# Two-layer transformer with two attention branches, gated convolution and feed-forward

A Trainium2 kernel in raw Bass, and a series of changes to it. Each change is traced through the code, then its result is given.

Each engine has its own program over the same stages; `passes` turns a stage's trips into a loop followed by a last trip, and `wait` computes a semaphore value from the trip and the stage's counts. The sync engine loads weight blocks, which are split into `w_hi` and `w_lo`, and in `steps` the tensor engine forms each product from three matmuls of high and low parts. In `attention` the tensor engine writes scores to PSUM, the vector engine masks them and takes the negated maximum, and the scalar engine exponentiates into `probs` and sums into `rsum`. The vector engine then multiplies by `rinv`, and the tensor engine transposes `probs` and multiplies by the values. The result of each head pair goes to one plane of `br_hi` (scalar engine) and `br_lo` (vector engine), which the merge stages read.

## The inputs

The reference program's inputs, by name, type and shape:

~~~text
x: float32 [1, 512, 1024]
c: float32 [1, 1024]
ctx: float32 [1, 256, 1024]
c_ctx: float32 [1024]
w_ada: float32 [2, 1024, 6144]
b_ada: float32 [2, 6144]
norm1_g: float32 [2, 1024]
norm2_g: float32 [2, 1024]
w_in: float32 [2, 1024, 6912]
b_gate: float32 [2, 3072]
na_rpb: float32 [2, 8, 15, 31]
sw_sink: float32 [2, 8]
conv_w: float32 [2, 3, 512]
w_br_a: float32 [2, 512, 1024]
w_br_b: float32 [2, 512, 1024]
w_br_c: float32 [2, 512, 1024]
w_o: float32 [2, 1024, 1024]
w_ffn_up: float32 [2, 1024, 5632]
w_ffn_down: float32 [2, 2816, 1024]
final_norm_g: float32 [1024]
~~~

## The kernel

This version passes the check below. Parts that the changes do not touch are left out, as marked.

~~~python
from contextlib import ExitStack
import concourse.bass as bass
from concourse import mybir
F32 = mybir.dt.float32
F32R = mybir.dt.float32r
ALU = mybir.AluOpType
ACT = mybir.ActivationFunctionType
AX = mybir.AxisListType
P = 128
D_MODEL = 1024
KC = D_MODEL // P
SEQ = 512
CTX = 256
TALL = SEQ + CTX
DEPTH = 2
GRID_W = 64
ROWS = SEQ // GRID_W
HD = 64
NA_HEADS = 8
WIN_ROWS, WIN_COLS = 8, 16
RPB = (2 * WIN_ROWS - 1) * (2 * WIN_COLS - 1)
RPB_W = 2 * WIN_COLS - 1
SW_HEADS = 8
PAIRS = 4
ADA_W = 256
ADA_FIRST = 2 * D_MODEL // ADA_W
BR = 512
D_FF = 2816
HALF_FF = D_FF // P // 2
EPS = 1e-6
ROPE_THETA = 10000.0
NEG = -1e30
QSCALE = HD ** -0.5
RPB_PAD = 8
SEG = (WIN_ROWS - 1) * RPB_W + 32
CT_QA, CT_KA, CT_VA, CT_QB, CT_KB, CT_VB, CT_X, CT_GB, CT_GC, CT_ZG = 0, 4, 8, 12, 16, 17, 18, 22, 26, 30
# ... lines 37 to 49 left out
    def pos(self, tag):
        return self.tags.index(tag)
PRIMED = dict(ada_rows_copied=1, ada_cols_done=1, ada_cols_added=1, sq_added=2, bias_done=1, masked=1, o_lo=1,
              gate_ready=1, mix_done=1, mixed=1, u_done=1, c_done=1, x_updated=2, silu_done=1, act_done=1,
              h_lo_done=2, c_lo=1, act_lo=1)
def attention_tiles(kind, layer):
# ... lines 56 to 65 left out
    return tiles
def chunk_groups(tile):
    _, _, width, band, _ = tile
    cols = [(v, BAND_END - width - BAND0 + P * n) for n, v in enumerate(band)]
    cols += [(4, BAND_END - BAND0), (5, BAND_END - BAND0 + P)]
    return [cols[n:n + 2] for n in range(0, len(cols), 2)]
# ... lines 72 to 128 left out
def build(nc, x, c, ctx, c_ctx, w_ada, b_ada, norm1_g, norm2_g, w_in, b_gate, rpb, sw_sink, conv_w,
# ... lines 130 to 144 left out
    with stack:
        def sb(where, name, shape, dt=F32):
            return where.enter_context(nc.sbuf_tensor(name, shape, dt))
        def sem(name):
            return stack.enter_context(nc.semaphore(name))
# ... lines 150 to 223 left out
        with ExitStack() as r:
            r.enter_context(nc.sbuf_tensor("under_y", [P, 3 * TALL], F32))
            y_fm = sb(r, "y_fm", [P, KC, SEQ])
            y_tok = sb(r, "y_tok", [P, 2, D_MODEL])
        psum = stack.enter_context(nc.psum_tensor("psum", [P, 8 * 512], F32))
        def bank(n, width=512):
            return psum[:, 512 * n:512 * n + width]
# ... lines 231 to 253 left out
        CONSTS = 3 + DEPTH * 9 + 4
        WI = w_in.rearrange("l (kc p) (ct f) -> l ct p kc f", p=P, f=P)
        WI64 = w_in.rearrange("l (kc p) (ct f) -> l ct p kc f", p=P, f=HD)
        WADA = w_ada.rearrange("l (kc p) (g f) -> l g p kc f", p=P, f=ADA_W)
        WBR = {"A": w_br_a.rearrange("l (kc p) (d f) -> l d p kc f", p=P, f=P),
               "B": w_br_b.rearrange("l (e kc p) (d f) -> l d e p kc f", e=2, p=HD, f=P),
               "C": w_br_c.rearrange("l (kc p) (d f) -> l d p kc f", p=P, f=P)}
        WO = w_o.rearrange("l (kc p) (d f) -> l d p kc f", p=P, f=P)
        WUP = w_up.rearrange("l (kc p) (ct f) -> l ct p kc f", p=P, f=P)
        WDN = w_down.rearrange("l (kc p) (d f) -> l d p kc f", p=P, f=P)
# ... lines 264 to 320 left out
        def passes(eng, st, body, first=0):
            for i in range(first):
                body(i)
            if st.trips > first + 1:
                with eng.Fori(first, st.trips - 1) as i:
                    body(i)
            body(st.trips - 1)
        def at(st, name, i, k):
            return i * st.counts[name] + (st.base.get(name, 0) + k)
        def wait(eng, st, name, i, k=None):
            v = at(st, name, i, st.counts[name] if k is None else k)
            if not (isinstance(v, int) and v <= 0):
                eng.wait_ge(s[name], v)
# ... lines 334 to 343 left out
        def h_ready(st):
            return lambda eng, kc: wait(eng, st, "h_lo_done", kc // 2, kc % 2 + 1)
        def wait_before(eng, st, name, i):
            if name in st.counts:
# ... lines 348 to 353 left out
        def wait_total(eng, st, name):
            v = st.base.get(name, 0)
            if v > 0:
                eng.wait_ge(s[name], v)
        def segs(width):
            return [(0, 0, SEQ)] + ([(1, SEQ, TALL)] if width == TALL else [])
        def width_of(l):
            return TALL if l == 0 else SEQ
        def perm(ap):
            return ap.rearrange("p (r c) -> p c r", c=GRID_W)
        def grid(ap):
            return ap.rearrange("p (c r) -> p c r", r=ROWS)
        def chunk(t, i, k, n=2):
            if isinstance(i, int):
                return t[:, n * i + k, :]
            return t[:, :, :].rearrange("p (c k) t -> p c k t", k=n)[:, i, k, :]
        def x_chunk(i, k, n):
            return chunk(x_t, i, k, n)
        def pair_of(st, i):
            return PAIRS - 1 if st.name in ("Az", "Bz") else i
        def tile_of(t, i):
            return t[:, i, :]
        pair = tile_of
        def ada_col(l, e, piece, i, k):
            return ada[:, l, e, KC * piece:KC * piece + KC].rearrange("p (c k) -> p c k", k=2)[:, i, k:k + 1]
        def mod_col(which, e, i, k):
            return a_mod[:, which, e, :].rearrange("p (c k) -> p c k", k=2)[:, i, k:k + 1]
        def vec_col(l, first, i):
            if isinstance(i, int):
                return vec[:, l, first + i:first + i + 1]
            return vec[:, l, first:P].rearrange("p (a b) -> p a b", b=1)[:, i, :]
        def sink_col(l, e, i):
            return sink[:, l, 4 * e:4 * e + 4].rearrange("p (a b) -> p a b", b=1)[:, i, :]
        def rpb_runs(i, e):
            seg = rpb_seg[:, :, :].rearrange("p (i e) w -> p i e w", e=2)[:, i, e, :]
            return bass.AP(seg.tensor, seg.offset, [list(seg.ap[0]), [1, 32], [RPB_W, ROWS]])
        def score_base(kind, e):
            return 768 + 512 * e if kind == "A" else 1024 * (1 + e)
        def turn_bank(kind, g):
            return (6, 4 if kind == "A" else 0)[g % 2]
        def out_bank(kind, n):
            return (7, 5 if kind == "A" else 1)[n % 2]
        def q_pieces_a(dst, width, b):
            out_ = [(grid(dst[:, 0:SEQ]), perm(bank(b)))]
            return out_ + ([(dst[:, SEQ:TALL], bank(b + 1, CTX))] if width == TALL else [])
        def k_pieces_a(dst):
            src = perm(bank(2))
            return [(grid(dst[:, 64:64 + SEQ]), src), (grid(dst[:, 0:64]), src[:, 56:64, :]),
                    (grid(dst[:, 576:640]), src[:, 0:8, :]), (dst[:, 640:640 + CTX], bank(3, CTX))]
        def v_pieces_a():
            src = perm(bank(0))
            return [(grid(v_fm_a[:, 64:SEQ]), src[:, 0:56, :]), (grid(v_fm_a[:, 0:64]), src[:, 56:64, :]),
                    (v_fm_a[:, SEQ:TALL], bank(1, CTX))]
        def out_pieces(dst, kind, i, n, q0):
            pieces = []
            for e in range(2):
                part = slice(HD * e, HD * e + HD)
                src = bank(out_bank(kind, n))[part, P * e:P * e + P]
                d = dst[part, i, :]
                if kind == "A" and q0 < SEQ:
                    c0 = q0 // ROWS
                    pieces.append((perm(d[:, 0:SEQ])[:, c0:c0 + P // ROWS, :], grid(src)))
                else:
                    pieces.append((d[:, q0:q0 + P], src))
            return pieces
        block = stack.enter_context(nc.Block())
        @block.sync
        def _(sp):
            def const(dst, src):
                sp.dma_start(dst, src).then_inc(s_const, 16)
            const(tok[:, 0:4, :], x.rearrange("b (t p) d -> p (b t) d", p=P))
            const(tok[:, 4:6, :], ctx.rearrange("b (t p) d -> p (b t) d", p=P))
# ... lines 426 to 443 left out
            def load(blk):
# ... lines 445 to 448 left out
                if not (isinstance(last, int) and last < 0):
                    sp.wait_ge(s_whi, last + 1)
                    wait_lo(sp, last)
                for dst, src in block_source(st, i, k):
                    sp.dma_start(dst, src).then_inc(s_load[st.slots[k]], 16)
            first = stage_of["ada", 0]
            load(block_at(first, 0, 0))
            load(block_at(first, 0, 1))
            for st in stages:
                def body(i, st=st):
                    for k in range(st.per):
                        load(block_at(st, i, k + 2))
                if st.per:
                    passes(sp, st, body)
                if st.name == "A0":
                    wait_total(sp, st, "masked")
                    wait(sp, stage_of["norm1", st.layer], "h_lo_done", 0, 1)
                    for h in range(NA_HEADS):
                        off = RPB_PAD + (st.layer * NA_HEADS + h) * RPB - 8
                        src = bass.AP(rpb.tensor, off, [[1, P // ROWS], [RPB_W, ROWS], [1, SEG]])
                        sp.dma_start(rpb_back[:, h, :], src).then_inc(s_rpb, 16)
            for t in range(SEQ // P):
                sp.wait_ge(s_ytok, t + 1)
                sp.dma_start(out[0, t * P:(t + 1) * P, :], y_tok[:, t % 2, :]).then_inc(s_out[t % 2], 16)
            for n in range(2):
                sp.wait_ge(s_out[n], 16 * (SEQ // P // 2))
        @block.gpsimd
        def _(pool):
            prime(pool, "bias_done", "sq_added")
            pool.sem_inc(s_wlo, by_vector)
            pool.memset(eps[:], EPS)
            pool.memset(ones[:], 1.0).then_inc(s_ones, 1)
# ... lines 481 to 483 left out
            def add_squares(st, i, n):
                for k in range(n):
                    wait(pool, st, "sq_ready", i, k + 1)
                    wait(pool, st, "sq_added", i, k)
                    w = TALL if st.name == "load" else width_of(st.layer)
                    pool.tensor_tensor(ssum[:, 0:w], ssum[:, 0:w], sq[:, k % 2, 0:w], ALU.add)\
                        .then_inc(s["sq_added"], 1)
# ... lines 491 to 501 left out
                                   ALU.subtract).then_inc(s_wlo, 1)
            new_sum(1)
            number = 1
            for st in stages:
                if st.name == "out" or (st.name == "down1"):
                    number += 1
                    if st.name == "out":
                        wait(pool, stage_of["split", st.layer], "h_lo_done", 3)
                    else:
                        wait(pool, stage_of["up1", st.layer], "act_lo", HALF_FF - 1)
                    new_sum(number)
                if st.name == "load":
                    add_squares(st, 0, 8)
                def body(i, st=st):
                    if st.name in ("A", "Az"):
                        wait(pool, st, "masked", i, 0)
                        for v in range(3):
                            for e in range(2):
                                run = rpb_runs(pair_of(st, i), e)
                                ins = pool.tensor_tensor(
                                    bias[:, v, e, :].rearrange("p (b r) -> p b r", r=8), run,
                                    mask_a[:, v, :].rearrange("p (b r) -> p b r", r=8), ALU.add)
                        ins.then_inc(s["bias_done"], 1)
                    for k in range(st.per):
                        split_lo(block_at(st, i, k + 2))
                    if st.name in ("out", "down1"):
                        add_squares(st, i, 2)
                if st.per or st.name == "Az":
                    passes(pool, st, body)
                if st.name == "A0":
                    pool.wait_ge(s_const, 16 * CONSTS)
                    pool.wait_ge(s_rpb, 16 * NA_HEADS * (st.layer + 1))
                    back = rpb_back[:, :, :]
                    pool.tensor_copy(rpb_seg[:, :, :],
# ... lines 536 to 539 left out
        def _(pe):
            def steps(st, i, k, dst, rhs_hi, rhs_lo, nk, width, first=True, last=True, kc0=0, ready=None):
                b = block_at(st, i, k)[3]
                pe.wait_ge(s_whi, b + 1)
                wait_lo(pe, b)
                slot = st.slots[k]
                for kc in range(nk):
# ... lines 547 to 549 left out
                    for n, (w, r) in enumerate(((w_hi, rhs_hi), (w_hi, rhs_lo), (w_lo, rhs_hi))):
                        for _, t0, t1 in segs(width):
                            ins = pe.matmul(psum[:, dst * 512 + t0:dst * 512 + t1], w[:, slot, cols],
                                            r[:, kc0 + kc, t0:t1], start=first and kc == 0 and n == 0,
                                            stop=last and kc == nk - 1 and n == 2)
# ... lines 555 to 602 left out
            wait(pe, ld, "x_cols_copied", 0)
            pe.wait_ge(s_vec, DEPTH)
            def stage_ada(st):
                pe.wait_ge(s_cond, 4)
# ... lines 607 to 633 left out
            def attention(st, kind, i, ahead=None, tail=None):
                tiles = attention_tiles(kind, st.layer)
                N = len(tiles)
                def scores(n):
                    q0, k0, width, _, _ = tiles[n]
                    for e in range(2):
                        base = score_base(kind, e)
                        rows_ = slice(HD * e, HD * e + HD)
                        if n > 0:
                            wait(pe, st, "exp_done", i, 2 * (n - 1) + e + 1)
                        for first, keys, count in ((BAND_END - width, k0, width), (BAND_END, 640, CTX)):
                            for m, (q, kk) in enumerate(((q_hi, k_hi), (q_hi, k_lo), (q_lo, k_hi))):
                                if count:
                                    ins = pe.matmul(psum[:, base + first:base + first + count],
                                                    q[rows_, q0:q0 + P], kk[rows_, keys:keys + count],
                                                    start=m == 0, stop=m == 2)
                        ins.then_inc(s["scores_done"], 1)
                def fill(part, count):
                    for _ in range(count if part else 0):
                        next(part, None)
                share = [KC * (n + 1) // (N - 1) - KC * n // (N - 1) for n in range(N - 1)][::-1] + [0]
                if kind == "A":
                    wait_before(pe, st, "q_lo", i)
                    wait_before(pe, st, "k_lo", i)
                else:
                    wait(pe, st, "q_lo", i)
                scores(0)
                if kind == "A":
                    values_turn(st, i, v_fm_a, 0)
                g0 = 0
                for n, tile in enumerate(tiles):
                    if n + 1 < N:
                        scores(n + 1)
                    groups = chunk_groups(tile)
                    if n == 0 and kind == "A":
                        wait(pe, st, "v_lo", i)
                    if n == 0:
                        fill(ahead, 1)
                    wait(pe, st, "p_done", i, 2 * n + 2)
                    def turn(g):
                        gg = g0 + g
                        if gg >= 2:
                            wait(pe, st, "pt_lo", i, gg - 1)
                        for m, (_, col) in enumerate(groups[g]):
                            for e in range(2):
                                ins = pe.transpose(
                                    bank(turn_bank(kind, gg))[:, (2 * m + e) * P:(2 * m + e + 1) * P],
                                    probs[:, n % 2, e, col:col + P], ident[:])
                        ins.then_inc(s["pt_done"], 1)
                    def values(g):
                        gg = g0 + g
                        wait(pe, st, "pt_lo", i, gg + 1)
                        if g == 0:
                            wait(pe, st, "o_lo", i, max(n - 1, 0))
                        for m, (v, _) in enumerate(groups[g]):
                            cols = slice(2 * m * P, 2 * m * P + 2 * P)
                            for w, (vv, pp) in enumerate(((v_hi, pt_hi), (v_hi, pt_lo), (v_lo, pt_hi))):
                                ins = pe.matmul(bank(out_bank(kind, n), 2 * P), vv[:, v * P:(v + 1) * P],
                                                pp[:, gg % 2, cols],
                                                start=g == 0 and m == 0 and w == 0,
                                                stop=g == len(groups) - 1 and m == len(groups[g]) - 1 and w == 2)
                        if g == len(groups) - 1:
                            ins.then_inc(s["o_done"], 1)
                    turn(0)
                    for g in range(len(groups)):
                        if g + 1 < len(groups):
                            turn(g + 1)
                        if g == 0:
                            fill(ahead, share[n] - (n == 0))
                        if n == N - 1:
                            fill(tail, KC // 2 if g == 0 else 2)
                        values(g)
                    if n == N - 1:
                        fill(tail, KC)
                    g0 += len(groups)
            def stage_a0(st):
                width = width_of(st.layer)
                ready = h_ready(stage_of["norm1", st.layer])
                pe.wait_ge(s_ms, 2 * st.layer + 1)
                together(*[steps(st, 0, st.pos(tag), b, h_hi, h_lo, KC, w, ready=ready)
                           for tag, b, w in (("q", 4, width), ("k", 2, TALL), ("v", 0, TALL))])
            def stage_a(st):
                width = width_of(st.layer)
                def body(i):
                    attention(st, "A", i, ahead=steps(st, i, st.pos("q"), 0, h_hi, h_lo, KC, width),
                              tail=steps(st, i, st.pos("k"), 2, h_hi, h_lo, KC, TALL))
                    wait(pe, st, "q_lo", i)
                    project(st, i, st.pos("v"), 0, h_hi, h_lo, KC, TALL)
# ... lines 722 to 736 left out
                def body(i):
                    wait(pe, st, "o_lo", i, 0)
                    project(st, i, 0, 0, h_hi, h_lo, 4, width, last=False)
                    project(st, i, 1, 0, h_hi, h_lo, 4, width, first=False, kc0=4)
                    attention(st, "B", i)
# ... lines 742 to 748 left out
                def body(i):
                    if st.ada:
                        ada_half(st, i, 0)
                    wait(pe, st, "gate_ready", i, 0)
                    project(st, i, st.pos("z"), 0, h_hi, h_lo, KC, width)
                    if st.ada:
                        ada_half(st, i, 1)
                    wait(pe, st, "mix_done", i, 0)
                    project(st, i, st.pos("m"), 2, br_hi, br_lo, 4, width)
                    if st.ada:
                        ada_turn(st, i, 0)
# ... lines 760 to 763 left out
                def body(i):
                    wait(pe, st, "c_done", i, 0)
                    for k in range(3):
                        project(st, i, k, 2 * k, h_hi, h_lo, KC, width)
                passes(pe, st, body)
            def stage_out(st):
# ... lines 770 to 772 left out
                def body(i):
                    for k in range(2):
                        wait(pe, st, "x_updated", i, k - 1)
                        project(st, i, k, 2 * k, h_hi, h_lo, KC, width,
                                ready=ready if isinstance(i, int) and i == 0 and k == 0 else None)
                passes(pe, st, body, first=1)
            def stage_up(st):
# ... lines 780 to 784 left out
                else:
                    wait(pe, stage_of["down0", st.layer], "x_updated", 3)
                def body(i):
                    wait(pe, st, "silu_done", i, 0)
                    if isinstance(i, int) and i == 0 and ready:
                        together(steps(st, i, 0, 0, h_hi, h_lo, KC, width, ready=ready),
                                 steps(st, i, 1, 2, h_hi, h_lo, KC, width, ready=ready))
                        return
                    project(st, i, 0, 0, h_hi, h_lo, KC, width)
                    wait(pe, st, "act_done", i, 0)
                    project(st, i, 1, 2, h_hi, h_lo, KC, width)
                passes(pe, st, body, first=1 if ready else 0)
            def stage_down(st):
# ... lines 798 to 800 left out
                def body(i):
                    for d in range(2):
                        wait(pe, st, "x_updated", i, d - 1)
                        if st.ada:
                            ada_half(st, i, 2 * d)
                        project(st, i, st.pos(f"d{d}"), 2 * d, a_hi, a_lo, KC, width, last=False)
                        if st.ada:
                            ada_half(st, i, 2 * d + 1)
                        project(st, i, st.pos(f"e{d}"), 2 * d, a_hi, a_lo, HALF_FF - KC, width, first=False,
                                kc0=KC)
                        if st.ada:
                            ada_turn(st, i, d)
# ... lines 813 to 842 left out
        def _(act):
            prime(act, "ada_rows_copied", "gate_ready", "silu_done")
            def split_hi(blk):
# ... lines 846 to 853 left out
                act.activation(w_hi[:, slot, 0:w], w_raw[:, slot, 0:w], ACT.Identity).then_inc(s_whi, 1)
            def copy(dst, src, scale=1.0):
                return act.activation(dst, src, ACT.Identity, scale=scale)
            warmed = [0]
# ... lines 858 to 869 left out
            split_hi(block_at(first, 0, 2))
            act.wait_ge(s_vec, DEPTH)
            act.activation(cond[:, :, 0], vec[:, 0, V_C:V_C + KC], ACT.Silu).then_inc(s_cond, 1)
            act.activation(cond[:, :, 1], vec[:, 0, V_CC:V_CC + KC], ACT.Silu).then_inc(s_cond, 1)
# ... lines 874 to 898 left out
                def body(i):
                    for k in range(2):
                        wait(act, st, "normed", i, k + 1)
                        for e, t0, t1 in segs(width):
                            ins = act.activation(chunk(h_hi, i, k)[:, t0:t1], normed_t[:, k, t0:t1], ACT.Identity,
                                                 bias=ada_col(st.layer, e, shift, i, k))
                        ins.then_inc(s["h_hi_done"], 1)
# ... lines 906 to 910 left out
            def values_hi(st, i, b):
                wait(act, st, "vt_done", i)
                copy(v_hi[:], psum[:, b * 512:b * 512 + TALL]).then_inc(s["v_hi"], 1)
            def attention(st, kind, i, first_done=None, before_last=None):
                tiles = attention_tiles(kind, st.layer)
                def exps(n, e):
                    if n >= len(tiles):
                        return
                    wait(act, st, "max_done", i, 2 * n + e + 1)
                    c0, c1 = BAND_END - tiles[n][2], SINK + (kind == "B")
                    act.activation(probs[:, n % 2, e, c0 - BAND0:c1 - BAND0],
                                   psum[:, score_base(kind, e) + c0:score_base(kind, e) + c1], ACT.Exp,
                                   bias=nmax[:, n % 2, e:e + 1],
                                   accum_out=rsum[:, n % 2, e:e + 1]).then_inc(s["exp_done"], 1)
# ... lines 925 to 929 left out
                for n, tile in enumerate(tiles):
                    groups = chunk_groups(tile)
                    def turned(g):
                        wait(act, st, "pt_done", i, g0 + g + 1)
                        w = 2 * P * len(groups[g])
                        copy(pt_hi[:, (g0 + g) % 2, 0:w], bank(turn_bank(kind, g0 + g), w)).then_inc(s["pt_hi"], 1)
                    if n == len(tiles) - 1 and before_last:
                        before_last()
                    turned(0)
                    exps(n + 1, 0)
                    if len(groups) > 1:
                        turned(1)
                    exps(n + 1, 1)
                    if len(groups) > 2:
                        turned(2)
                    g0 += len(groups)
                    wait(act, st, "o_done", i, n + 1)
                    for dst, src in out_pieces(br_hi, kind, pair_of(st, i), n, tile[0]):
                        ins = copy(dst, src)
                    ins.then_inc(s["o_hi"], 1)
                    if n == 0 and first_done:
                        first_done()
            def v_out(st, i):
                wait_block(act, st, i, st.pos("v"))
                for dst, src in v_pieces_a():
                    ins = copy(dst, src)
                ins.then_inc(s["v_copied"], 1)
            def stage_a0(st):
                wait(act, stage_of["norm1", st.layer], "h_lo_done", 3)
                wait_block(act, st, 0, st.pos("q"))
                qk_hi(q_pieces_a(q_hi, width_of(st.layer), 4), "q_hi", QSCALE)
                wait_block(act, st, 0, st.pos("k"))
                qk_hi(k_pieces_a(k_hi), "k_hi", 1.0)
                v_out(st, 0)
                split_hi(block_at(st, 0, 3))
                split_hi(block_at(st, 0, 4))
            def stage_a(st):
                width = width_of(st.layer)
                def body(i):
                    def next_q():
                        wait_block(act, st, i, st.pos("q"))
                        qk_hi(q_pieces_a(q_hi, width, 0), "q_hi", QSCALE)
                    attention(st, "A", i, lambda: split_hi(block_at(st, i, 2)), next_q)
                    wait_block(act, st, i, st.pos("k"))
                    qk_hi(k_pieces_a(k_hi), "k_hi", 1.0)
                    split_hi(block_at(st, i, 3))
                    v_out(st, i)
                    split_hi(block_at(st, i, 4))
# ... lines 978 to 985 left out
            def stage_bkv(st):
# ... lines 987 to 993 left out
                wait(act, st, "k_lo", 0)
                copy(v_fm[:, :], psum[:, 2048:2048 + TALL]).then_inc(s["v_copied"], 1)
                split_hi(block_at(st, 0, 3))
                values_hi(st, 0, 6)
            def stage_b(st):
                width = width_of(st.layer)
                def body(i):
                    split_hi(block_at(st, i, 2))
                    wait_block(act, st, i, 1)
                    swap_halves(st, i, bank(0))
                    wait(act, st, "rope_step", i)
                    qk_hi([(q_hi[:, 0:SEQ], rc[:])] + ([(q_hi[:, SEQ:TALL], bank(1, CTX))] if width == TALL else []),
                          "q_hi", QSCALE)
                    split_hi(block_at(st, i, 3))
                    attention(st, "B", i)
# ... lines 1009 to 1012 left out
                def body(i):
                    if st.ada:
                        split_hi(block_at(st, i, 2))
                        split_hi(block_at(st, i, 3))
                    else:
                        split_hi(block_at(st, i, 2))
                    wait_block(act, st, i, st.pos("z"))
                    wait(act, st, "mix_done", i, 0)
                    act.activation(gate[:, 0:width], psum[:, 0:width], ACT.Sigmoid,
                                   bias=vec_col(st.layer, V_BGATE + KC * number, i)).then_inc(s["gate_ready"], 1)
                    if st.ada:
                        split_hi(block_at(st, i, 4))
                        ada_rows(st, i, 0)
                        split_hi(block_at(st, i, 5))
                    else:
                        split_hi(block_at(st, i, 3))
                warm(ACT.Sigmoid)
                passes(act, st, body)
            def stage_c(st):
                width = width_of(st.layer)
                wait(act, stage_of["mergeB", st.layer], "mixed", 7)
                def body(i):
                    split_hi(block_at(st, i, 2))
                    wait_block(act, st, i, 0)
                    wait(act, st, "u_done", i, 0)
                    copy(cx_sb[:, 0:width], psum[:, 0:width]).then_inc(s["cx_copied"], 1)
                    split_hi(block_at(st, i, 3))
                    split_hi(block_at(st, i, 4))
                    wait(act, st, "c_done", i)
                    copy(pair(br_hi, i)[:, 0:width], c_out[:, 0:width]).then_inc(s["c_hi"], 1)
                passes(act, st, body)
            def stage_split(st):
                width = width_of(st.layer)
                wait(act, stage_of["mergeC", st.layer], "mixed", 7)
                def body(i):
                    for k in range(2):
                        copy(chunk(h_hi, i, k)[:, 0:width], chunk(merged, i, k)[:, 0:width])\
                            .then_inc(s["h_hi_done"], 1)
                passes(act, st, body)
            def stage_tiles(st):
                def body(i):
                    half = st.per // 2
                    for k in range(st.per):
                        split_hi(block_at(st, i, k + 2))
                        if st.ada and st.tags[k][0] == "a" and int(st.tags[k][1:]) % 2:
                            ada_rows(st, i, int(st.tags[k][1:]) // 2)
                    if "sq_ready" in st.counts:
                        squares(st, i, 2, "x_updated")
                passes(act, st, body)
            def stage_up(st):
                width = width_of(st.layer)
                warm(ACT.Silu)
                def body(i):
                    split_hi(block_at(st, i, 2))
                    wait_block(act, st, i, 0)
                    wait(act, st, "act_done", i, 0)
                    act.activation(silu_sb[:, 0:width], psum[:, 0:width], ACT.Silu).then_inc(s["silu_done"], 1)
                    split_hi(block_at(st, i, 3))
                    wait(act, st, "act_done", i)
                    copy(tile_of(a_hi, i)[:, 0:width], act_sb[:, 0:width]).then_inc(s["act_hi"], 1)
# ... lines 1073 to 1093 left out
            for t in range(SEQ // P):
                act.wait_ge(s_yT, t + 1)
                if t >= 2:
                    act.wait_ge(s_out[t % 2], 16 * (t // 2))
                copy(y_tok[:, t % 2, :], psum[:, 1024 * (1 + t % 2):1024 * (2 + t % 2)]).then_inc(s_ytok, 1)
        @block.vector
        def _(dve):
            prime(dve, "ada_cols_added", "masked", "o_lo", "mix_done", "mixed", "u_done", "c_done", "x_updated",
                  "act_done", "h_lo_done", "c_lo", "act_lo")
            def rest(dst, src, hi, scale=1.0):
                return dve.scalar_tensor_tensor(dst, src, scale, hi.bitcast(F32), ALU.mult, ALU.subtract)
            for l in range(DEPTH):
                dve.wait_ge(s_vecT, l + 1)
                dve.tensor_copy(vec[:, l, 0:V_END], bank(4 + l, V_END)).then_inc(s_vec, 1)
            ld = stage_of["load", 0]
            for ch in range(KC):
# ... lines 1110 to 1152 left out
            def stage_norm(st, width, number, which, shift):
                modulation(st, which, (SC1, SC2)[which], (V_N1, V_N2)[which], number)
                inverse(width, number)
                def body(i):
                    for k in range(2):
                        wait(dve, st, "h_lo_done", i, k - 1)
                        for e, t0, t1 in segs(width):
                            ins = dve.scalar_tensor_tensor(normed_t[:, k, t0:t1], chunk(x_t, i, k)[:, t0:t1],
# ... lines 1161 to 1163 left out
                    for k in range(2):
                        wait(dve, st, "h_hi_done", i, k + 1)
                        for e, t0, t1 in segs(width):
                            ins = dve.scalar_tensor_tensor(chunk(h_lo, i, k)[:, t0:t1], normed_t[:, k, t0:t1],
                                                           ada_col(st.layer, e, shift, i, k),
                                                           chunk(h_hi, i, k)[:, t0:t1].bitcast(F32), ALU.add,
                                                           ALU.subtract)
                        ins.then_inc(s["h_lo_done"], 1)
                passes(dve, st, body)
            def qk_lo(st, i, his, pieces, name, scale):
                wait(dve, st, name + "_hi", i)
                for (dst, src), (hi, _) in zip(pieces, his):
                    ins = rest(dst, src, hi, scale)
                ins.then_inc(s[name + "_lo"], 1)
            def values_lo(st, i, b):
                wait(dve, st, "v_hi", i)
                rest(v_lo[:], psum[:, b * 512:b * 512 + TALL], v_hi[:]).then_inc(s["v_lo"], 1)
            def attention(st, kind, i, before_last=None):
                tiles = attention_tiles(kind, st.layer)
                marks = [0]
                def front(n, e):
                    if n >= len(tiles):
                        return
                    q0, _, width, band, variant = tiles[n]
                    base = score_base(kind, e)
                    wait(dve, st, "scores_done", i, 2 * n + e + 1)
                    if kind == "B" and n == 0:
                        dve.tensor_copy(psum[:, base + SINK:base + SINK + 1], sink_col(st.layer, e, pair_of(st, i)))\
                           .then_inc(s["sunk"], 1)
                        wait(dve, st, "sunk", i, e + 1)
                    if width:
                        if kind == "A":
                            at_ = psum[:, base + BAND_END - width:base + BAND_END]
                            by = bias[:, variant, e, :]
                        elif q0 == 0:
                            at_, by = psum[:, base + 3 * P:base + 4 * P], mask_b[:, 1, :]
                        elif q0 == SEQ - P:
                            at_, by = psum[:, base + 2 * P:base + 3 * P], mask_b[:, 0, :]
                        else:
                            at_ = psum[:, base + P:base + 5 * P].rearrange("p (a b) -> p a b", b=2 * P)[:, :, 0:P]
                            by = mask_b[:, :, :]
                        dve.tensor_tensor(at_, at_, by, ALU.add).then_inc(s["masked"], 1)
                        wait(dve, st, "masked", i, 2 * n + e + 1)
                    c0, c1 = BAND_END - width, SINK + (kind == "B")
                    dve.tensor_reduce(nmax[:, n % 2, e:e + 1], psum[:, base + c0:base + c1], AX.X, ALU.max,
                                      negate=True).then_inc(s["max_done"], 1)
                def normalise(n):
                    for e in range(2):
                        wait(dve, st, "exp_done", i, 2 * n + e + 1)
                        dve.reciprocal(rinv[:, n % 2, e:e + 1], rsum[:, n % 2, e:e + 1]).then_inc(s["inv_done"], 1)
                    for e in range(2):
                        wait(dve, st, "inv_done", i, 2 * n + e + 1)
                        c0 = BAND_END - tiles[n][2] - BAND0
                        part = probs[:, n % 2, e, c0:CTX_END - BAND0]
                        dve.tensor_scalar(part, part, rinv[:, n % 2, e:e + 1], None, ALU.mult)\
                           .then_inc(s["p_done"], 1)
                if kind == "A":
                    wait(dve, st, "bias_done", i)
                front(0, 0)
                front(0, 1)
                if kind == "A":
                    values_lo(st, i, 0)
                normalise(0)
                g0 = 0
                for n, tile in enumerate(tiles):
                    groups = chunk_groups(tile)
                    def turned(g):
                        wait(dve, st, "pt_hi", i, g0 + g + 1)
                        par, w = (g0 + g) % 2, 2 * P * len(groups[g])
                        rest(pt_lo[:, par, 0:w], bank(turn_bank(kind, par), w), pt_hi[:, par, 0:w]).then_inc(s["pt_lo"], 1)
                    if n == len(tiles) - 1 and before_last:
                        before_last()
                    front(n + 1, 0)
                    turned(0)
                    front(n + 1, 1)
                    for g in range(1, len(groups)):
                        turned(g)
                    g0 += len(groups)
                    if n + 1 < len(tiles):
                        normalise(n + 1)
                    wait(dve, st, "o_hi", i, n + 1)
                    for (dst, src), (hi, _) in zip(out_pieces(br_lo, kind, pair_of(st, i), n, tile[0]),
                                                   out_pieces(br_hi, kind, pair_of(st, i), n, tile[0])):
                        ins = rest(dst, src, hi)
                    ins.then_inc(s["o_lo"], 1)
            def stage_a0(st):
                width = width_of(st.layer)
                qk_lo(st, 0, q_pieces_a(q_hi, width, 4), q_pieces_a(q_lo, width, 4), "q", QSCALE)
                qk_lo(st, 0, k_pieces_a(k_hi), k_pieces_a(k_lo), "k", 1.0)
            def stage_a(st):
                width = width_of(st.layer)
                def body(i):
                    attention(st, "A", i, lambda: qk_lo(st, i, q_pieces_a(q_hi, width, 0),
                                                        q_pieces_a(q_lo, width, 0), "q", QSCALE))
                    qk_lo(st, i, k_pieces_a(k_hi), k_pieces_a(k_lo), "k", 1.0)
                passes(dve, st, body)
            def rotate(st, i, src):
                wait(dve, st, "swapped", i)
# ... lines 1262 to 1273 left out
                def body(i):
                    rotate(st, i, bank(0))
                    qk_lo(st, i, [(q_hi[:, a:b], None) for a, b in parts],
                          [(q_lo[:, a:b], rc[:] if a == 0 else bank(1, CTX)) for a, b in parts], "q", QSCALE)
                    attention(st, "B", i)
# ... lines 1279 to 1281 left out
                def body(i):
                    wait_block(dve, st, i, st.pos("m"))
                    wait(dve, st, "gate_ready", i)
                    m = tile_of(merged, i)[:, 0:width]
                    if st.name == "mergeA":
                        dve.tensor_tensor(m, psum[:, 1024:1024 + width], gate[:, 0:width], ALU.mult)\
                           .then_inc(s["mix_done"], 1)
                    else:
                        wait(dve, st, "mixed", i, 0)
                        dve.tensor_tensor(mix[:, 0:width], psum[:, 1024:1024 + width], gate[:, 0:width], ALU.mult)\
                           .then_inc(s["mix_done"], 1)
                        wait(dve, st, "mix_done", i)
                        dve.tensor_tensor(m, m, mix[:, 0:width], ALU.add).then_inc(s["mixed"], 1)
                    if st.ada:
                        ada_cols(st, i, 0)
# ... lines 1297 to 1332 left out
            def stage_split(st):
                width = width_of(st.layer)
                wait(dve, stage_of["mergeC", st.layer], "mixed", 7)
                def body(i):
                    for k in range(2):
                        wait(dve, st, "h_hi_done", i, k + 1)
                        rest(chunk(h_lo, i, k)[:, 0:width], chunk(merged, i, k)[:, 0:width],
                             chunk(h_hi, i, k)[:, 0:width]).then_inc(s["h_lo_done"], 1)
                passes(dve, st, body)
            def stage_residual(st, piece, last_blocks):
                width = width_of(st.layer)
                def body(i):
                    for k in range(2):
                        wait_block(dve, st, i, st.pos(last_blocks[k]))
                        for e, t0, t1 in segs(width):
                            xs = chunk(x_t, i, k)[:, t0:t1]
                            ins = dve.scalar_tensor_tensor(xs, psum[:, 1024 * k + t0:1024 * k + t1],
                                                           ada_col(st.layer, e, piece, i, k), xs, ALU.mult, ALU.add)
                        ins.then_inc(s["x_updated"], 1)
                        if st.ada:
                            ada_cols(st, i, k)
# ... lines 1354 to 1356 left out
                def body(i):
                    wait_block(dve, st, i, 1)
                    wait(dve, st, "silu_done", i)
                    wait(dve, st, "act_lo", i, 0)
                    dve.tensor_tensor(act_sb[:, 0:width], psum[:, 1024:1024 + width], silu_sb[:, 0:width], ALU.mult)\
                       .then_inc(s["act_done"], 1)
                    wait(dve, st, "act_hi", i)
                    rest(tile_of(a_lo, i)[:, 0:width], act_sb[:, 0:width], tile_of(a_hi, i)[:, 0:width])\
                        .then_inc(s["act_lo"], 1)
# ... lines 1366 to 1389 left out
_INS = ["x", "c", "ctx", "c_ctx", "w_ada", "b_ada", "norm1_g", "norm2_g", "w_in", "b_gate", "na_rpb", "sw_sink",
# ... lines 1391 to 1410 left out
def kernel(**inputs):
# ... lines 1412 to 1416 left out
    def give(name, a):
        a = np.ascontiguousarray(a)
        arrays[f"in_{name}"] = a
        args.append(nc.dram_tensor(f"in_{name}", a.shape, mybir.dt.from_np(a.dtype), kind="ExternalInput").ap())
# ... lines 1421 to 1428 left out
    out = nc.dram_tensor("out_0", (1, SEQ, D_MODEL), F32, kind="ExternalOutput").ap()
# ... lines 1430 to 1433 left out
~~~

## The check

Each version is built for the chip and then run in the instruction-level simulator with its race detector on. The run must end, and the outputs must be finite and agree with the reference within bounds. A version can fail by a data race (a PSUM bank conflict among them), a semaphore race, a deadlock, NaN or inf, wrong values, a read of memory that it has not written, or a refusal by the build. The simulator fills memory that was never written with NaN and refuses most reads of bytes that still belong to an earlier tile.

## Change 1, to the kernel above

~~~diff
--- before.py
+++ after.py
@@ -667,8 +667,7 @@
                     groups = chunk_groups(tile)
                     if n == 0 and kind == "A":
                         wait(pe, st, "v_lo", i)
-                    if n == 0:
-                        fill(ahead, 1)
+                    fill(ahead, max(share[n] - 1, 0))
                     wait(pe, st, "p_done", i, 2 * n + 2)
                     def turn(g):
                         gg = g0 + g
@@ -699,7 +698,7 @@
                         if g + 1 < len(groups):
                             turn(g + 1)
                         if g == 0:
-                            fill(ahead, share[n] - (n == 0))
+                            fill(ahead, min(share[n], 1))
                         if n == N - 1:
                             fill(tail, KC // 2 if g == 0 else 2)
                         values(g)
~~~

The tensor engine now issues all but one of each tile's `ahead` steps before its `p_done` wait and the remaining one after the turns. Two things are to be checked: whether the last `ahead` step still follows the final `scores` call, so that `q_hi` and `q_lo` are rewritten only after their last read, and whether bank 0 is free of `v_hi` and `v_lo` reads when the steps write it.

The first N - 1 entries of `share` telescope to `KC` = 8 and the last is 0. A tile issues `max(share[n] - 1, 0)` plus `min(share[n], 1)` steps, which is `share[n]`. For six tiles of 128 queries the shares are 2, 2, 1, 2, 1, 0, so the eighth step is issued in tile 4 at `g == 0`. That tile opened with `scores(5)`, the last reader of `q_hi` and `q_lo`. For four tiles the shares are 3, 3, 2, 0, and the eighth step is issued in tile 2, which opened with `scores(3)`. The Trainium skill's page on TensorE states that matmuls complete in program order, so a finished q block implies finished scores. `next_q` waits for that block before writing `q_hi`, and `qk_lo` waits for `q_hi`.

The steps write at most columns 0 to 767, banks 0 and 1. `values_lo(st, i, 0)` reads the same span after waiting for `v_hi`, then raises `v_lo`. The tensor engine still waits for `v_lo` at `n == 0`, ahead of the first `fill`. Turns use banks 6 and 4 and outputs 7 and 5. The steps read weights, `h_hi` and `h_lo`, none of which `p_done` guards.

Verdict: it passes the check.

Result: the version passed the check.

## Change 2, on top of change 1

~~~diff
--- before.py
+++ after.py
@@ -369,8 +369,6 @@
             return t[:, :, :].rearrange("p (c k) t -> p c k t", k=n)[:, i, k, :]
         def x_chunk(i, k, n):
             return chunk(x_t, i, k, n)
-        def pair_of(st, i):
-            return PAIRS - 1 if st.name in ("Az", "Bz") else i
         def tile_of(t, i):
             return t[:, i, :]
         pair = tile_of
@@ -514,10 +512,11 @@
                     add_squares(st, 0, 8)
                 def body(i, st=st):
                     if st.name in ("A", "Az"):
+                        pair_ = i if st.name == "A" else PAIRS - 1
                         wait(pool, st, "masked", i, 0)
                         for v in range(3):
                             for e in range(2):
-                                run = rpb_runs(pair_of(st, i), e)
+                                run = rpb_runs(pair_, e)
                                 ins = pool.tensor_tensor(
                                     bias[:, v, e, :].rearrange("p (b r) -> p b r", r=8), run,
                                     mask_a[:, v, :].rearrange("p (b r) -> p b r", r=8), ALU.add)
@@ -943,7 +942,7 @@
                         turned(2)
                     g0 += len(groups)
                     wait(act, st, "o_done", i, n + 1)
-                    for dst, src in out_pieces(br_hi, kind, pair_of(st, i), n, tile[0]):
+                    for dst, src in out_pieces(br_hi, kind, i, n, tile[0]):
                         ins = copy(dst, src)
                     ins.then_inc(s["o_hi"], 1)
                     if n == 0 and first_done:
@@ -1187,7 +1186,7 @@
                     base = score_base(kind, e)
                     wait(dve, st, "scores_done", i, 2 * n + e + 1)
                     if kind == "B" and n == 0:
-                        dve.tensor_copy(psum[:, base + SINK:base + SINK + 1], sink_col(st.layer, e, pair_of(st, i)))\
+                        dve.tensor_copy(psum[:, base + SINK:base + SINK + 1], sink_col(st.layer, e, i))\
                            .then_inc(s["sunk"], 1)
                         wait(dve, st, "sunk", i, e + 1)
                     if width:
@@ -1222,7 +1221,6 @@
                 front(0, 1)
                 if kind == "A":
                     values_lo(st, i, 0)
-                normalise(0)
                 g0 = 0
                 for n, tile in enumerate(tiles):
                     groups = chunk_groups(tile)
@@ -1230,6 +1228,7 @@
                         wait(dve, st, "pt_hi", i, g0 + g + 1)
                         par, w = (g0 + g) % 2, 2 * P * len(groups[g])
                         rest(pt_lo[:, par, 0:w], bank(turn_bank(kind, par), w), pt_hi[:, par, 0:w]).then_inc(s["pt_lo"], 1)
+                    normalise(n)
                     if n == len(tiles) - 1 and before_last:
                         before_last()
                     front(n + 1, 0)
@@ -1238,11 +1237,9 @@
                     for g in range(1, len(groups)):
                         turned(g)
                     g0 += len(groups)
-                    if n + 1 < len(tiles):
-                        normalise(n + 1)
                     wait(dve, st, "o_hi", i, n + 1)
-                    for (dst, src), (hi, _) in zip(out_pieces(br_lo, kind, pair_of(st, i), n, tile[0]),
-                                                   out_pieces(br_hi, kind, pair_of(st, i), n, tile[0])):
+                    for (dst, src), (hi, _) in zip(out_pieces(br_lo, kind, i, n, tile[0]),
+                                                   out_pieces(br_hi, kind, i, n, tile[0])):
                         ins = rest(dst, src, hi)
                     ins.then_inc(s["o_lo"], 1)
             def stage_a0(st):
~~~

The change removes `pair_of`, indexes the outputs and the sink by `i`, gives the bias its own `pair_`, and moves `normalise(n)` to the head of each tile. Two things are to be checked: whether `i` equals the head pair wherever `out_pieces` and `sink_col` now take it, stage "Az" included, and whether `normalise(n)` signals `p_done` without a circular wait through `o_hi` and `o_lo`.

The pool's new line `pair_ = i if st.name == "A" else PAIRS - 1` shows that "Az" attends pair 3 whatever its index. `stage_a` projects the following pair beside each attention, so its trips 0 to 2 attend pairs 0 to 2, and the single trip of "Az" has `i` = 0. The scalar engine now sends the output of "Az" through `out_pieces(br_hi, kind, i, n, tile[0])` to `dst[part, 0, :]`, and the vector engine does the same in `br_lo`. Plane 3 of `br_hi` is left unwritten.

In layer 0 the first merge runs `project(st, i, st.pos("m"), 2, br_hi, br_lo, 4, width)`, whose `r[:, kc0 + kc, t0:t1]` reaches plane 3 at `kc` = 3. The simulator refuses that read. Plane 0, overwritten by pair 3, is a second fault, but it shows only in compared outputs.

`sink_col` runs under kind "B", where `i` is the pair. For later tiles `normalise(n)` waits for `exp_done`, raised by `exps(n, 1)` before the scalar engine's preceding `o_done` wait, so no circle forms there. The unwritten plane of `br_hi` decides.

Verdict: it reads memory that it has not written, or goes out of bounds.

Result: the version read memory that it had not written, or went out of bounds.

~~~text
RuntimeError: Attempt to read data for sbuf tensor br_hi (id: 34) accessed memory that's potentially conflicting with
  - tok (line 147, 
~~~

## Change 3, on top of change 1

~~~diff
--- before.py
+++ after.py
@@ -1187,7 +1187,7 @@
                     base = score_base(kind, e)
                     wait(dve, st, "scores_done", i, 2 * n + e + 1)
                     if kind == "B" and n == 0:
-                        dve.tensor_copy(psum[:, base + SINK:base + SINK + 1], sink_col(st.layer, e, pair_of(st, i)))\
+                        dve.tensor_copy(psum[:, base + SINK:base + SINK + 1], sink_col(st.layer, e, i))\
                            .then_inc(s["sunk"], 1)
                         wait(dve, st, "sunk", i, e + 1)
                     if width:
@@ -1222,7 +1222,6 @@
                 front(0, 1)
                 if kind == "A":
                     values_lo(st, i, 0)
-                normalise(0)
                 g0 = 0
                 for n, tile in enumerate(tiles):
                     groups = chunk_groups(tile)
@@ -1230,6 +1229,7 @@
                         wait(dve, st, "pt_hi", i, g0 + g + 1)
                         par, w = (g0 + g) % 2, 2 * P * len(groups[g])
                         rest(pt_lo[:, par, 0:w], bank(turn_bank(kind, par), w), pt_hi[:, par, 0:w]).then_inc(s["pt_lo"], 1)
+                    normalise(n)
                     if n == len(tiles) - 1 and before_last:
                         before_last()
                     front(n + 1, 0)
@@ -1238,8 +1238,6 @@
                     for g in range(1, len(groups)):
                         turned(g)
                     g0 += len(groups)
-                    if n + 1 < len(tiles):
-                        normalise(n + 1)
                     wait(dve, st, "o_hi", i, n + 1)
                     for (dst, src), (hi, _) in zip(out_pieces(br_lo, kind, pair_of(st, i), n, tile[0]),
                                                    out_pieces(br_hi, kind, pair_of(st, i), n, tile[0])):
~~~

The vector engine now normalises each tile at the head of its own pass instead of ahead of it, and `sink_col` is indexed by `i`. Two things are to be checked: whether `i` equals the head pair in every stage that runs `attention` with kind "B", and whether `normalise(n)`, now after the `o_hi` wait of the preceding tile, signals `p_done` without a circular wait.

The copy that uses `sink_col` stands under `kind == "B"`. The body of `stage_b` projects its own q and then calls `attention(st, "B", i)`, so its trips count pairs 0 to 3 with no separate last pair. `pair_of` returns `i` for stage "B", so `out_pieces` writes the plane whose sink is read.

For n ≥ 1 the vector engine reaches `normalise(n)` after `o_hi` n. That needs `o_done` n, hence `p_done` 2n from `normalise(n - 1)`, the `pt_lo` counts of tile n - 1 and `o_lo` max(n - 2, 0), all issued earlier on the vector engine. Before its `o_done` wait the scalar engine needs `max_done` 2n + 2 from `front(n, 1)`, whose `scores(n)` the tensor engine issued before waiting for `p_done` 2n.

`normalise(n)` waits for `exp_done` 2n + 2, raised by `exps(n, 1)` before that `o_done` wait. The chain has no circle. One call per tile gives 2N increments. Slot `n % 2` of `rinv` was last read for tile n - 2, whose `p_done`, `pt_done` and `pt_hi` the vector engine has since followed.

Verdict: it passes the check.

Result: the version passed the check.
